# A change to a kernel

A Trainium2 kernel in Tile. Each change is traced through the code before it is run; then its result is given, and at the end why.

## The inputs

From the reference program:

~~~python
D_MODEL = 1024
BATCH = 1
SEQ = 256
DEPTH = 2
D_MIX = D_MODEL
HEAD_DIM = 64
RET_HEADS = 4
RET_WIDTH = RET_HEADS * HEAD_DIM
RET_CHUNK = 128
ROPE_BASE = 10000.0
NSA_HEADS = 8
NSA_KV_HEADS = 2
NSA_GROUP = NSA_HEADS // NSA_KV_HEADS
NSA_WIDTH = NSA_HEADS * HEAD_DIM
NSA_KV_WIDTH = NSA_KV_HEADS * HEAD_DIM
CMP_LEN = 32
CMP_STRIDE = 16
SEL_LEN = 64
N_SELECT = 16
WINDOW = 512
NSA_QBLOCK = 64
N_BRANCH = 3
FORCE_SCORE = 1.0e4
LRU_WIDTH = D_MIX - RET_WIDTH - NSA_WIDTH
LRU_BLOCKS = 4
LRU_BLOCK_DIM = LRU_WIDTH // LRU_BLOCKS
CONV_WIDTH = 4
LRU_C = 8.0
DEEPNORM_ALPHA = (2.0 * DEPTH) ** 0.25
DEEPNORM_BETA = (8.0 * DEPTH) ** -0.25
LN_EPS = 1e-5
IN_SIZES = (RET_WIDTH,) * 4 + (NSA_WIDTH,) + (NSA_KV_WIDTH,) * 6 + (NSA_WIDTH, NSA_HEADS * N_BRANCH, LRU_WIDTH, LRU_WIDTH)
D_IN = sum(IN_SIZES)
IN_SPLIT_POINTS = tuple(int(v) for v in np.cumsum(IN_SIZES)[:-1])
N_MIXERS = 2
DSW_GROUPS = ((128, 1), (512, 4), (2048, 16))
DSW_N_GROUPS = len(DSW_GROUPS)
def setup_inputs(seed=0):
    out = dict(first_inputs(seed))
    for name, value in second_inputs(seed + 1).items():
        if name != "x":
            out[name + "_2"] = value
    return out
def setup_inputs(seed=0):
    import zlib
    import numpy as np
    out = dict(_drawn_inputs(seed))
    spreads = {}
    factors = {'nsa_cmp_pos': 4.6,
     'lru_conv_b': 4.727,
     'lru_b_a': 8.0,
     'lru_b_x': 8.0,
     'norm_mix_2': 6.167,
     'norm_ffn_2': 3.516,
     'a_q_gain_2': 8.0,
     'a_k_gain_2': 8.0,
     'b_q_gain_2': 8.0,
     'b_k_gain_2': 8.0}
    for name, (base, spread) in spreads.items():
        noise = np.random.default_rng([zlib.crc32(name.encode()), seed]).standard_normal(out[name].shape)
        drawn = base * np.exp(spread * noise) if base else spread * noise
        out[name] = __import__('jax').numpy.asarray(drawn.astype(out[name].dtype))
    for name, factor in factors.items():
        out[name] = (out[name] * factor).astype(out[name].dtype)
    return out
~~~

## The kernel

This version passes the check below. Parts that the changes do not touch are left out, as marked.

~~~python
import math
from contextlib import ExitStack
import numpy as np
import concourse.bass as bass
import concourse.tile as tile
from concourse import mybir
F32 = mybir.dt.float32
F32R = mybir.dt.float32r
AF = mybir.ActivationFunctionType
OP = mybir.AluOpType
AX = mybir.AxisListType
S, D, DEPTH, DFF = 256, 1024, 2, 4096
ALPHA = (2.0 * DEPTH) ** 0.25
LN_EPS, RMS_EPS = 1e-5, 1e-6
NEG = -1e30
BIG = 3.0e38
NSA_C0 = 1024
REL_BUCKETS, REL_MAX = 32, 2048
def _pair(c0):
    return np.concatenate([np.r_[c0 + 64 * r:c0 + 64 * r + 64, c0 + 64 * (4 + r):c0 + 64 * (4 + r) + 64]
                           for r in range(4)])
def _chunks():
    r8 = list(range(8))
    halves = (r8[:4], r8[4:])
    ng, nq = _pair(2304), _pair(1024)
# ... lines 26 to 64 left out
CHUNKS = _chunks()
# ... lines 66 to 69 left out
W_TOTAL = _o
T_COS, T_SIN, T_NSIN = 0, 64, 128
T_VT, T_CM, T_DEC, T_MASK, T_BD = 192, 240, 272, 1296, 1552
T_N = 1560
P_POS, P_CW, P_CB, P_BA, P_BX, P_LAM, P_GAIN, P_G = 0, 128, 144, 148, 152, 156, 160, 164
P_N = 196
def _wrow(name, l, r):
    if name == "w_out" and 2 <= r < 6:
        return _pair(256)[(r - 2) * 128:(r - 1) * 128]
    return np.arange(r * 128, r * 128 + 128)
def _pack_weights(inp):
    w = np.empty(W_TOTAL, np.float32)
    for k, (a, l, rows, cols) in CHUNKS.items():
        off, nk, n = OFFS[k]
        m = 64 * nk * n
        for i in range(2):
            r = np.stack([_wrow(a, l, x) for x in rows[i * nk // 2:(i + 1) * nk // 2]], axis=1)
            w[off + i * m:off + i * m + m] = np.asarray(inp[a])[l][r.reshape(-1)][:, cols].reshape(-1)
    return w
# ... lines 89 to 116 left out
def _bucket(dist):
    n = np.maximum(dist, 0)
    nf = np.maximum(n, 1).astype(np.float32)
    half = REL_BUCKETS // 2
    large = half + (np.log(nf / np.float32(half)) / np.float32(math.log(REL_MAX / half))
                    * np.float32(REL_BUCKETS - half)).astype(np.int32)
    return np.where(n < half, n, np.minimum(large, REL_BUCKETS - 1))
def _onehot():
    m = np.arange(256)
    parts = [(2 * (127 - m) + 1, 1, 128), (2 * (127 - m), 1, 128), (2 * (127 - m) - 1, 1, 128),
             (2 * (127 - m), 4, 512), (2 * (127 - m), 16, 2048), (255 - np.arange(384), 1, 2048)]
    cols = []
    for d, dilation, window in parts:
        o = np.zeros((33, len(d)), np.float32)
        ok = (d >= 0) & (d <= window) & (d % dilation == 0)
        o[np.where(ok, _bucket(d), 32), np.arange(len(d))] = 1.0
        cols.append(o)
    return np.concatenate(cols, axis=1)
# ... lines 135 to 178 left out
    def __init__(self, halves, per, n):
        self.halves, self.per, self.n = halves, per, n
    def of(self, k, part):
        i, j = divmod(k, self.per)
        return self.halves[i][part][:, j * self.n:(j + 1) * self.n]
    def h(self, k):
        return self.of(k, 0)
    def l(self, k):
        return self.of(k, 1)
BANKS = {"acc": 2, "o": 1, "s": 3, "t": 2}
OUT_TAGS = ('acc', 'acc', 'o', 't')
EARLY = (0,)
HYB = [
    ("s A1.0 A1.1 turn.1 turn.0 ksw tab A3.0 A3.1 kvc cmp nq0 A2.0 lx A2.1 nq1 br.1 br.0 ret brt.1 brt.0 "
     "conv1 retn conv0 a2.1 rett a3.0 a1.1 ng0 lg a0.1 a3.1 lru ng1 O0.0 y1 a2.0 a1.0 y3 a0.0 y2 O1.0 O2.0 "
     "x O0.1 [ O3.0 S0 O2.1 O1.1 R0.0 O3.1 R0.1 ] S1 R1.0 R1.1"),
    ("A1.0 A3.0 A1.1 kvc nq1 nq0 A3.1 A2.0 turn.0 A2.1 turn.1 cmp ret retn ksw br.0 br.1 brt.0 a3.0 a0.0 "
     "brt.1 a2.0 rett a0.1 [ ng0 ] a1.0 a1.1 lx conv1 conv0 lg lru y2 a2.1 ng1 a3.1 O0.0 O2.0 y3 O3.0 y1 "
     "O1.0 O2.1 x S0 O1.1 O0.1 R0.0 O3.1 S1 R0.1 R1.0 R1.1")]
DSW = ("k0.0 b0 q0.0 b1 b3 q0.1 k0.1 q1.0 v0.0 v0.1 k1.0 k1.1 b2 q1.1 q3.0 q3.1 q2.0 v1.0 v1.1 q2.1 a0.1 "
    "k2.0 a0.0 a1.1 v2.0 k2.1 k3.0 k3.1 a1.0 v2.1 a2.0 v3.0 a2.1 v3.1 a3.0 a3.1 O0.0 [ O1.0 O1.1 R0.1 "
    "R0.0 O0.1 R1.0 R1.1 ]")
MOBA = ("b0 b1 q1.0 q0.0 q1.1 v1 a1.0.0 q0.1 v0 a1.0.1 a1.1.1 b2 q2.0 a0.1.1 a1.1.0 a0.0.0 a0.1.0 q2.1 a0.0.1 "
    "q3.0 v2 a2.0.1 a2.0.0 q3.1 b3 v3 a2.1.0 a3.1.0 a2.1.1 O0.0 a3.0.0 a3.0.1 O2.0 O1.0 O3.0 a3.1.1 R0.0 "
    "O2.1 O1.1 O3.1 O0.1 [ R0.1 R1.0 ] R1.1")
FFN = " ".join(["E r U1 U2"] + [f"D{c}.0 D{c}.1" + (f" U{c + 3}" if c < 13 else "") for c in range(14)]
               + ["D14.0 D15.0 [ D14.1 R0.0 D15.1 R0.1 ] R1.0 R1.1"])
FFN = [FFN, FFN]
TLSIM = True
APART = (False, True)
LN_ACT = (False, False)
W_BUFS = 8
R_BUFS = 3
WARM = 48
E2_BUFS = 5
Y_BUFS = 4
QT_BUFS = 4
V_BUFS = 3
PR_BUFS = 4
PT_BUFS = 3
PR2_BUFS = 5
PT2_BUFS = 5
LONG_BUFS = 4
def body(ctx, tc, a, out, stop=None):
    nc = tc.nc
    V, A, T, G = nc.vector, nc.scalar, nc.tensor, nc.gpsimd
    wts = a["wts"]
    cst = ctx.enter_context(tc.tile_pool(name="cst", bufs=1))
    wp = ctx.enter_context(tc.tile_pool(name="wp", bufs=3))
    ap_ = ctx.enter_context(tc.tile_pool(name="act", bufs=1))
    sp = ctx.enter_context(tc.tile_pool(name="small", bufs=3))
    ctx1 = ctx.enter_context(ExitStack())
    one = ctx1.enter_context(tc.tile_pool(name="block1", bufs=1))
    ps = ctx.enter_context(tc.tile_pool(name="ps", bufs=4, space=bass.MemoryType.PSUM))
    dr = ctx.enter_context(tc.tile_pool(name="dr", bufs=1, space=bass.MemoryType.DRAM))
    def e2(name="e2"):
        return ap_.tile([128, 512], F32, name=name, tag="e2", bufs=E2_BUFS)
    def bank(tag, name):
        return ps.tile([128, 512], F32, name=name, tag=tag, bufs=BANKS[tag])
    def small(n, name):
        return sp.tile([128, n], F32, name=name, tag=name)
    def load_half(key, i, pieces=1):
        off, nk, n = OFFS[key]
        m = nk // 2 * n
        h = wp.tile([128, 1024], F32R, name="wh", tag="wh", bufs=W_BUFS)
        l = wp.tile([128, 1024], F32R, name="wl", tag="wl", bufs=W_BUFS)
        rt = wp.tile([128, 1024], F32, name="wr", tag="wr", bufs=R_BUFS)
        w = m // pieces
        for c in range(0, m, w):
            raw = rt[:, c:c + w]
            nc.sync.dma_start(raw, bass.AP(tensor=wts.tensor, offset=wts.offset + off + i * 128 * m + c,
                                           ap=[[m, 128], [1, w]]))
            split(h[:, c:c + w], l[:, c:c + w], raw)
        return h, l
    def load(key):
        off, nk, n = OFFS[key]
        return Chunk([load_half(key, i) for i in range(2)], nk // 2, n)
    def mm3(o, sh, sl, mh, ml, start, stop):
        T.matmul(o, sh, mh, start=start, stop=False)
        T.matmul(o, sh, ml, start=False, stop=False)
        T.matmul(o, sl, mh, start=False, stop=stop)
    def new_xT():
        return (ap_.tile([128, 8, S], F32R, name="xh", tag="xh"), ap_.tile([128, 8, S], F32R, name="xl", tag="xl"))
    def split(h, l, src):
        A.activation(h, src, AF.Copy)
        V.tensor_tensor(l, src, h.bitcast(F32), op=OP.subtract)
    zero = cst.tile([128, 128], mybir.dt.bfloat16, name="zero")
# ... lines 266 to 277 left out
    ident = cst.tile([128, 128], F32, name="ident")
    tab = one.tile([128, T_N], F32, name="tab")
    par = cst.tile([128, P_N], F32, name="par")
# ... lines 281 to 283 left out
    xn = [cst.tile([128, D], F32, name=f"xn{t}") for t in range(2)]
    rel = cst.tile([33, 24], F32, name="rel")
    mask = tab[:, T_MASK:T_MASK + 256]
    nhalf = cst.tile([128, 16], F32, name="nhalf")
    G.memset(nhalf, -0.5)
    bias_d = dr.tile([8, 1280], F32, name="bias_d")
    bias_m = dr.tile([16, 384], F32, name="bias_m")
    sp4 = cst.tile([128, 4], F32, name="sp4")
    nsp4 = cst.tile([128, 4], F32, name="nsp4")
    hb = cst.tile([128, 8], F32, name="hb")
    gains = cst.tile([128, 2], F32, name="gains")
    def behind(dst, src):
        G.tensor_copy(dst[:1, :1], src[:1, :1])
    def tables(src):
        behind(tab[:, T_DEC:], src)
        nc.sync.dma_start(tab[:, T_DEC:], a["tab"][:, 128 + T_DEC:])
    def setup():
        lam = par[:, P_LAM:P_LAM + 4]
        V.tensor_scalar(hb, par[:, P_BA:P_BA + 8], 0.5, None, op0=OP.mult)
        nlam, e, z, z2, s_ = (small(4, n) for n in ("nlam", "lame", "lamz", "lamz2", "lams"))
        V.tensor_scalar(nlam, lam, -1.0, None, op0=OP.mult)
        V.tensor_tensor(e, lam, nlam, op=OP.min)
        A.activation(e, e, AF.Exp)
        V.tensor_scalar(z, e, 2.0, None, op0=OP.add)
        V.reciprocal(z, z)
        V.tensor_tensor(z, z, e, op=OP.mult)
        V.tensor_tensor(z2, z, z, op=OP.mult)
# ... lines 311 to 314 left out
        V.tensor_tensor(s_, s_, z, op=OP.mult)
        V.tensor_scalar(nlam, nlam, 0.0, 4.0, op0=OP.max, op1=OP.mult)
        V.scalar_tensor_tensor(sp4, s_, 8.0, nlam, op0=OP.mult, op1=OP.add)
# ... lines 318 to 322 left out
    def biases(_):
        nc.sync.dma_start(rel, a["rel"])
        for c, n, h, m, dst in ((0, 512, 0, 8, bias_d[:, :512]), (512, 256, 0, 8, bias_d[:, 512:768]),
# ... lines 326 to 333 left out
            nc.sync.dma_start(dst, b_sb[:m, :n])
    def bias_rows(dst, src, row):
        n, w = dst.shape[1:]
        step = src.shape[1] if w == 256 else 256
        src = src[row:row + 1, :]
        for b in range(4):
            nc.sync.dma_start(dst[32 * b:32 * b + 32],
                              bass.AP(tensor=src.tensor, offset=src.offset + 96 - 32 * b,
                                      ap=[[1, 32], [step, n], [1, w]]))
        V.stream_shuffle(dst, dst, [31 - i for i in range(32)])
    def a_proj(chunks, out_, t, parity=False):
        ks = [(c, k) for c in chunks for k in range(2 * c.per)]
        q = slice(t, S, 2) if parity else slice(t * 128, t * 128 + 128)
        for i, (c, k) in enumerate(ks):
            mm3(out_, xh[:, i, q], xl[:, i, q], c.h(k), c.l(k), i == 0, i == len(ks) - 1)
    def b_proj(c, j, o):
        for k in range(8):
            q = slice(j * 128, j * 128 + 128)
            T.matmul(o, c.h(k)[:, q], xh[:, k], start=k == 0, stop=False)
            T.matmul(o, c.h(k)[:, q], xl[:, k], start=False, stop=False)
            T.matmul(o, c.l(k)[:, q], xh[:, k], start=False, stop=k == 7)
    def b_pair(key, name):
        c = load(key)
        o = bank("acc", name)
        for j in range(2):
            b_proj(c, j, o[:, j * 256:(j + 1) * 256])
        return o
    def rpow(o, v, n):
        G.tensor_tensor(o, v, nhalf[:, :n], op=OP.pow)
    def new_y():
        return (ap_.tile([128, 2, S], F32R, name="yh", tag="yh", bufs=Y_BUFS),
                ap_.tile([128, 2, S], F32R, name="yl", tag="yl", bufs=Y_BUFS))
    def accumulators():
        x = [bank(t, "o") for t in OUT_TAGS]
        return [x[:2], x[2:]]
    def out_steps(keys, ys):
# ... lines 370 to 385 left out
        return os_, {f"O{i}.{t}": (lambda i=i, t=t: part(i, t)) for i in range(n) for t in range(2)}
    def run(steps, order):
        with ExitStack() as s:
            for x in order.split():
                if x == "[":
                    s.enter_context(tc.manual_schedule(engines={T.engine}))
                elif x == "]":
                    s.close()
                else:
                    steps.pop(x)()
        assert not steps, steps
    def softmax_unit(scores, width, adds, gate=None, apart=False):
        ng = len(adds)
        pr = pool.tile([128, 512], F32, name="pr", tag="pr", bufs=PR_BUFS if pool is one else PR2_BUFS)
        nm, dn = small(4, "anm"), small(4, "adn")
        groups = [slice(i * width, i * width + width) for i in range(ng)]
        c, i, s0, s, row = 0, 0, 0, None, None
        for q, *ops, n in scores:
            if s is None or (apart and q.base_partition() != row):
                s, s0, row = bank("s", "as"), c, q.base_partition()
            if len(ops) == 1:
                T.matmul(s[:, c - s0:c - s0 + n], q, ops[0], start=True, stop=True)
            else:
                mm3(s[:, c - s0:c - s0 + n], q, *ops, True, True)
            c += n
            while i < ng and groups[i].stop <= c:
                x, y, m = pr[:, groups[i]], s[:, groups[i].start - s0:groups[i].stop - s0], adds[i]
                if len(m.shape) == 3:
                    x, y = (z.rearrange("p (b c) -> p b c", b=2) for z in (x, y))
                V.tensor_tensor_reduce(x, y, m, -1.0, BIG, OP.add, OP.min, nm[:, i:i + 1])
                i += 1
        for i, g in enumerate(groups):
            A.activation(pr[:, g], pr[:, g], AF.Exp, scale=-1.0, bias=nm[:, i:i + 1], accum_out=dn[:, i:i + 1])
        V.reciprocal(dn[:, :ng], dn[:, :ng])
        if gate is not None:
            V.tensor_tensor(dn[:, :ng], dn[:, :ng], gate, op=OP.mult)
        for i, g in enumerate(groups):
            V.tensor_scalar(pr[:, g], pr[:, g], dn[:, i:i + 1], None, op0=OP.mult)
        pt = pool.tile([128, 512], F32, name="pt", tag="pt", bufs=PT_BUFS if pool is one else PT2_BUFS)
        tp = bank("t", "atp")
        for j in range(0, c, 128):
            T.transpose(tp[:, j:j + 128], pr[:, j:j + 128], ident)
        A.activation(pt[:, :c], tp[:, :c], AF.Copy)
        return pt
    pool = one
    def hybrid(l, nxt, before):
        nonlocal xh, xl
        ys = [new_y() for _ in range(4)]
        qkT = one.tile([128, 4, S], F32, name="qkT", tag="qkT", bufs=1)
        qh, ql = (one.tile([128, 4, S], F32R, name=n, tag=n, bufs=1) for n in ("qh", "ql"))
        kh, kl = (one.tile([128, 2, S], F32R, name=n, tag=n, bufs=1) for n in ("kh", "kl"))
        v = one.tile([128, 2, 256], F32, name="nv", tag="nv", bufs=1)
        rv = one.tile([128, 2, 256], F32, name="rv", tag="rv", bufs=1)
        rg, vcb, *att = (one.tile([128, 2, S], F32, name=n, tag="long", bufs=LONG_BUFS)
                         for n in ("rg", "vcb", "att", "att"))
        vcb = vcb.rearrange("p k s -> p (k s)")
        pcT = one.tile([128, S], F32, name="pcT", tag="pcT", bufs=1)
        kch, kcl = (one.tile([128, 32], F32R, name=n, tag=n, bufs=1) for n in ("kch", "kcl"))
        mem, w, gate = {}, {}, [None] * 2
        if l == 0:
            w["A1"] = first
        def proj(n, t, cols):
            if n not in w:
                w[n] = [load((n, l, i)) for i in (0, 1)]
            o = bank("acc", n + "o")
            a_proj(w[n], o[:, :cols], t)
            return o
# ... lines 453 to 464 left out
        def turned(t):
            t1 = mem.pop(("rot", t))
            tp = bank("t", "rtp")
            for j in range(4):
                T.transpose(tp[:, j * 128:(j + 1) * 128], t1[:, j * 128:(j + 1) * 128], ident)
            A.activation(qkT[:, :, t * 128:t * 128 + 128], tp.rearrange("p (j s) -> p j s", j=4), AF.Copy)
        def ret_values(t):
            o = proj("A2", t, 512)
            A.activation(rv[:, t], o[:, :256], AF.Copy)
            A.activation(rg[:, t], o[:, 256:], AF.Tanh, scale=0.5)
            V.scalar_tensor_tensor(rg[:, t], rg[:, t], 1.0, o[:, 256:], op0=OP.add, op1=OP.mult)
        def nsa_values(t):
            o = proj("A3", t, 280)
            A.activation(v[:, t], o[:, :256], AF.Copy)
            g = gate[t] = small(24, "gate")
            A.activation(g, o[:, 256:280], AF.Tanh, scale=0.5)
            V.scalar_tensor_tensor(g, g, 1.0, tab[:, T_VT + 24 * t:T_VT + 24 * t + 24], op0=OP.add, op1=OP.mult)
        def cmp_rows():
            cw = mem["cw"] = []
            for kv in range(2):
                cw.append(one.tile([128, 1024], F32, name="cw", tag="big", bufs=2))
# ... lines 486 to 489 left out
            for j in range(2):
                t2 = e2("t2")
                pos = par[:, P_POS + 64 * l + 32 * j:P_POS + 64 * l + 32 * j + 32].rearrange("p (b c) -> p b c", b=2)
                for g in range(2):
                    ks = o[g * 64:g * 64 + 64, j * 256:(j + 1) * 256]
                    for b in range(2):
                        src = bass.AP(tensor=ks.tensor, offset=ks.offset + b, ap=[ks.ap[0], [2, 16], [16, 15]])
                        V.tensor_tensor(t2[b * 64:b * 64 + 64, :480].rearrange("p (c g n) -> p c g n", g=2, n=15)[:, :, g],
                                        src, pos[g * 64:g * 64 + 64, b, :, None].to_broadcast([64, 16, 15]), op=OP.add)
                t2s.append(t2)
        def keys():
            o = b_pair(("B", l, "ksw"), "ksw")
            split(*(x.rearrange("p b s -> p (b s)") for x in (kh, kl)), o)
        def queries(i):
            o = b_pair(("B", l, f"nq{i}"), "nq")
            hi, lo = (x[:, 2 * i:2 * i + 2].rearrange("p j s -> p (j s)") for x in (qh, ql))
            A.activation(hi, o, AF.Copy, scale=0.125)
            V.scalar_tensor_tensor(lo, o, 0.125, hi.bitcast(F32), op0=OP.mult, op1=OP.subtract)
        def ret_sums():
# ... lines 509 to 536 left out
        def ret_turned():
            yn = mem.pop("yn")
            ytp = bank("t", "ytp")
            for t in range(2):
                for j in range(2):
                    T.transpose(ytp[:, j * 256 + t * 128:j * 256 + t * 128 + 128],
                                yn[:, t * 256 + j * 128:t * 256 + j * 128 + 128], ident)
            split(ys[0][0], ys[0][1], ytp.rearrange("p (k s) -> p k s", k=2))
        def compress():
# ... lines 546 to 548 left out
                for kv in range(2):
                    T.matmul(cps[kv * 64:kv * 64 + 64, :30], cw[kv][:, i * 64:i * 64 + 64],
                             t2s[kv][:, i * 30:(i + 1) * 30], start=i == 0, stop=i == 15)
            vcT = one.tile([64, 128], F32, name="vcT", tag="vcT", bufs=1)
            kcb = one.tile([128, 32], F32, name="kcb", tag="kcb", bufs=1)
            G.memset(kcb, 0.0)
            G.memset(vcT, 0.0)
            V.tensor_copy(kcb[:64, 0:15], cps[:64, 0:15])
            V.tensor_copy(kcb[64:, 16:31], cps[:64, 15:30])
# ... lines 558 to 564 left out
        def branch(t):
# ... lines 566 to 569 left out
            pc = mem["pc", t] = one.tile([128, 8, 16], F32, name="pc", tag="pc", bufs=2)
# ... lines 571 to 582 left out
        def branch_turned(t):
            pc = mem.pop(("pc", t))
            pcp = bank("t", "pcp")
            T.transpose(pcp[:, :128], pc.rearrange("p h n -> p (h n)"), ident)
            A.activation(pcT[:, t * 128:t * 128 + 128], pcp[:, :128], AF.Copy)
        def attention(r, t):
            n = 128 * (t + 1)
            q = slice(t * 128, t * 128 + 128)
            hs = range(2)
            sg = [tuple(x[64 * g:64 * g + 64, r, q] for x in (qh, ql))
                  + tuple(x[64 * g:64 * g + 64, :, :n] for x in (kh, kl)) + (2 * n,) for g in hs]
            m = mask[:, 256 - n:]
            if t == 0:
                gt = gate[0].rearrange("p (g r b) -> p g r b", g=2, r=4)[:, :, r, 1:]
                pt = softmax_unit(sg, n, [m] * 4, gt, APART[0])
                pts = [pt[:, :256], pt[:, 256:512]]
            else:
                pts = [softmax_unit(sg[g:g + 1], n, [m] * 2, gate[1][:, 3 * (4 * g + r) + 1:3 * (4 * g + r) + 3])
                       for g in hs]
            op = bank("o", "nop")
            T.matmul(op[:, :128], vcb[:, r * 128:(r + 1) * 128], pcT[:, q], start=True, stop=False)
            for b in range(2):
                for j in range(t + 1):
# ... lines 606 to 610 left out
        def lru_rows():
            bdw = mem["bdw"] = one.tile([128, 512], F32, name="bdw", tag="long", bufs=LONG_BUFS)
            nc.sync.dma_start(bdw, a["bd"][:, l * 512:l * 512 + 512])
            o = b_pair(("B", l, "lx"), "lx")
            lxp = mem["lxp"] = one.tile([128, 2, 260], F32, name="lxp", tag="lxp", bufs=1)
            G.memset(lxp[:, :, :4], 0.0)
            A.activation(lxp[:, :, 4:], o.rearrange("p (j s) -> p j s", j=2), AF.Copy)
            mem["xc"], mem["la"], mem["lt"], mem["li"] = (
                one.tile([128, 512], F32, name=n, tag="lru", bufs=4) for n in ("xc", "la", "lt", "li"))
# ... lines 620 to 638 left out
        def lru():
            xc, la, lt, li = (mem[n] for n in ("xc", "la", "lt", "li"))
            a2 = e2("a2")
            A.activation(a2, la, AF.Square)
            V.scalar_tensor_tensor(lt, a2, 1.0, lt, op0=OP.add, op1=OP.mult)
            A.activation(lt, lt, AF.Sqrt, scale=0.25)
            V.scalar_tensor_tensor(li, li, 1.0, xc, op0=OP.add, op1=OP.mult)
            V.tensor_tensor(li, li, lt, op=OP.mult)
            for j in range(2):
                q = slice(j * 256, j * 256 + 256)
                V.tensor_tensor_scan(lt[:, q], la[:, q], li[:, q], 0.0, op0=OP.mult, op1=OP.add)
        def silu2(n):
            o = b_pair(("B", l, n), n)
            th = mem[n] = one.tile([128, 512], F32, name=n + "t", tag="gt", bufs=3)
            A.activation(th, o, AF.Tanh, scale=0.5)
            V.scalar_tensor_tensor(th, th, 1.0, o, op0=OP.add, op1=OP.mult)
        def gated(n, i):
            th, (yh, yl) = mem.pop(n), (x.rearrange("p k s -> p (k s)") for x in ys[i])
            if i == 1:
                V.scalar_tensor_tensor(th, mem["lt"], 0.5, th, op0=OP.mult, op1=OP.mult)
            else:
                V.tensor_tensor(th, th, att[i - 2].rearrange("p k s -> p (k s)"), op=OP.mult)
            split(yh, yl, th)
        def stats(t):
            if not gb:
                for nme in ("lng", "lnb"):
                    gb.append(one.tile([128, 1024], F32, name="lngb", tag="big", bufs=2))
# ... lines 666 to 689 left out
            mem["norm", t] = nm, rs, sub
        def norm(t, hf):
            q = halves[hf]
            nm, rs, sub = mem["norm", t]
            V.scalar_tensor_tensor(xn[t][:, q], xn[t][:, q], nm, gb[0][:, q], op0=sub, op1=OP.mult)
            V.scalar_tensor_tensor(xn[t][:, q], xn[t][:, q], rs, gb[1][:, q], op0=OP.mult, op1=OP.add)
            transposed(xT, t, hf, nxt)
        halves = [slice(hf * 512, hf * 512 + 512) for hf in range(2)]
        gb, xT = [], []
        os_, steps = out_steps([("O", l, i) for i in range(4)], ys)
        for t in range(2):
# ... lines 701 to 706 left out
            for r in range(4):
                steps[f"a{r}.{t}"] = lambda r=r, t=t: attention(r, t)
        steps |= {"kvc": cmp_rows, "ksw": keys, "ret": ret_sums, "retn": ret_norm, "rett": ret_turned,
                  "cmp": compress, "lx": lru_rows, "lru": lru, "lg": lambda: silu2("lg"),
                  "y1": lambda: gated("lg", 1), "x": lambda: before(att[0][:, 0])}
        if l == 0:
            steps |= {"tab": lambda: tables(kh.bitcast(F32)[:, 0]), "s": setup}
        run(steps, HYB[l])
        xh, xl = xT
    def transposed(xT, t, hf, gi):
        tp = bank("s", "xtp")
        for j in range(4):
            c = hf * 512 + j * 128
            T.transpose(tp[:, j * 128:j * 128 + 128], xn[t][:, c:c + 128], ident)
        h, l = (x[:, 4 * hf:4 * hf + 4, t * 128:t * 128 + 128] for x in xT)
        tv = tp.rearrange("p (j s) -> p j s", j=4)
        if gi is None:
            return split(h, l, tv)
        g = [par[:, P_G + 8 * gi + 4 * hf + j:P_G + 8 * gi + 4 * hf + j + 1] for j in range(4)]
        for j in range(4):
            A.activation(h[:, j], tv[:, j], AF.Copy, scale=g[j])
        for j in range(4):
            V.scalar_tensor_tensor(l[:, j], tv[:, j], g[j], h[:, j].bitcast(F32), op0=OP.mult, op1=OP.subtract)
    def rms(name):
        out_ = []
        for t in range(2):
            sq, ss, r = e2("sq"), small(2, name + "s"), small(1, name)
            for hf in range(2):
                A.activation(sq, xn[t][:, hf * 512:hf * 512 + 512], AF.Square, accum_out=ss[:, hf:hf + 1])
            V.tensor_tensor(r, ss[:, 0:1], ss[:, 1:2], op=OP.add)
            V.tensor_scalar(r, r, 1.0 / D, RMS_EPS, op0=OP.mult, op1=OP.add)
            rpow(r, r, 1)
            out_.append(r)
        return out_
    def head_norm(src, n, r, r2, name):
        ms, sq, o = small(n, name + "ms"), e2("qsq"), e2("qn")
        by = "p (h d) -> p h d"
        A.activation(o[:, :n * 64], src, AF.Copy)
        src = o[:, :n * 64]
        A.activation(sq[:, :n * 64], src, AF.Square)
        V.tensor_reduce(ms, sq[:, :n * 64].rearrange(by, d=64), axis=AX.X, op=OP.add)
        V.tensor_scalar(ms, ms, r2, RMS_EPS, op0=OP.mult, op1=OP.add)
        rpow(ms, ms, n)
        V.tensor_scalar(ms, ms, r, None, op0=OP.mult)
        V.tensor_tensor(o[:, :n * 64].rearrange(by, d=64), src.rearrange(by, d=64),
                        ms[:, :, None].to_broadcast([128, n, 64]), op=OP.mult)
        return o
    def squares(r, name):
        out_ = []
        for t in range(2):
            r2 = small(1, name)
            V.tensor_scalar(r2, r[t], r[t], 1.0 / 64, op0=OP.mult, op1=OP.mult)
            out_.append(r2)
        return out_
    def values(pairs, yh, yl):
        op = bank("o", "aop")
        n = len(pairs[0])
        for i in range(n):
            for hd in range(2):
                T.matmul(op[64 * hd:64 * hd + 64, :128], pairs[hd][i][0], pairs[hd][i][1], start=i == 0, stop=i == n - 1)
        split(yh, yl, op[:, :128])
    def residual_steps(os_, scale, gi):
        xT = []
        def add(t, hf):
            if gi is not None and not xT:
                xT.extend(new_xT())
# ... lines 773 to 782 left out
    def dsw(r, gi):
        nonlocal xh, xl
        ro = []
        def deviations():
            if not ro:
                o = bank("t", "ro")
                for t in range(2):
                    for u in range(2):
                        T.matmul(o[64 * t:64 * t + 64, u:u + 1], ident[:, u::2], r[t], start=True, stop=True)
                rp = small(2, "rp")
                A.activation(rp, o[:, :2], AF.Copy)
                ro.extend([rp[:, 0:1], rp[:, 1:2]])
            return ro
        r2 = squares(r, "r2")
        ys = [new_y() for _ in range(2)]
        mem = {}
        def biased(s):
            mem["b", s] = bias = pool.tile([128, 10, 128], F32, name="bias", tag="bias", bufs=2)
            bias_rows(bias, bias_d, 2 * s)
        def proj(n, s, t):
            if t == 0:
                mem["w", n, s] = [load(("d" + n, s, j)) for j in (0, 1)]
                mem[n, s] = (pool.tile([128, 2, 384], F32, name="dv", tag="v", bufs=V_BUFS) if n == "v" else
                             pool.tile([128, 4, S], F32, name=f"d{n}T", tag="qT", bufs=QT_BUFS))
            o = bank("acc", "d" + n)[:, :384]
            a_proj(mem["w", n, s], o, t, n == "v")
            dst = mem[n, s]
            if n == "v":
                return A.activation(dst[:, t], o, AF.Copy, scale=deviations()[t])
            x = head_norm(o, 6, r[t], r2[t], "d")
            tp = bank("t", "dtp")
            for j in range(3):
                T.transpose(tp[:, j * 128:j * 128 + 128], x[:, j * 128:j * 128 + 128], ident)
            A.activation(dst.rearrange("p g (u s) -> p g u s", u=2)[:, :3, :, t * 64:t * 64 + 64],
                         tp[:, :384].rearrange("p (j i u) -> p j u i", j=3, u=2),
                         AF.Copy, scale=gains[:, 0:1] if n == "q" else 1.0)
        def attend(s, t):
            bias, qT, kT, v = (mem[x, s] for x in "bqkv")
            yh, yl = ys[s // 2]
            q = slice(t * 128, t * 128 + 128)
            pairs = []
            for hd in range(2):
                b = slice(64 * hd, 64 * hd + 64)
                x = bias[:, 5 * hd:5 * hd + 5].rearrange("p b c -> p (b c)")
                x = bass.AP(tensor=x.tensor, offset=x.offset + 128 * (1 - t), ap=[x.ap[0], [256 + 128 * t, 2], [1, 256]])
                pt = softmax_unit([(qT[b, 0, q], kT[b, 0], 256), (qT[b, 1, q], kT[b, 1, q], 128),
                                   (qT[b, 2, q], kT[b, 2, q], 128)], 512, [x])
                pairs.append([(v[:, u, 128 * g + 64 * hd:128 * g + 64 * hd + 64], pt[:, 128 * j:128 * j + 128])
                              for j, (u, g) in enumerate(((0, 0), (1, 0), (t, 1), (t, 2)))])
            values(pairs, yh[:, s % 2, t::2], yl[:, s % 2, t::2])
        os_, steps = out_steps([("do", j) for j in range(2)], ys)
        for s in range(4):
            steps[f"b{s}"] = lambda s=s: biased(s)
            for t in range(2):
                steps |= {f"{n}{s}.{t}": lambda n=n, s=s, t=t: proj(n, s, t) for n in "qkv"}
                steps[f"a{s}.{t}"] = lambda s=s, t=t: attend(s, t)
        xT, more = residual_steps(os_, None, gi)
        run(steps | more, DSW)
        if xT:
            xh, xl = xT
    def moba(r, gi):
# ... lines 844 to 846 left out
        mem = {}
        def biased(s):
            mem["b", s] = bias = pool.tile([128, 4, 256], F32, name="mbias", tag="bias", bufs=2)
            bias_rows(bias, bias_m, 4 * s)
        def proj(s, t):
            if t == 0:
                mem["w", s] = [load(("mqk", s, j)) for j in (0, 1)]
                mem["q", s] = pool.tile([128, 4, S], F32, name="mqT", tag="qT", bufs=QT_BUFS)
            o = bank("acc", "mqk")
            a_proj(mem["w", s], o, t)
            qT = mem["q", s]
            x = head_norm(o, 8, r[t], r2[t], "m")
            tp = bank("t", "mtp")
            for j in range(4):
                T.transpose(tp[:, j * 128:j * 128 + 128], x[:, j * 128:j * 128 + 128], ident)
            tv = tp.rearrange("p (j s) -> p j s", j=4)
            q = slice(t * 128, t * 128 + 128)
            A.activation(qT[:, 0:2, q], tv[:, 0:2], AF.Copy, scale=gains[:, 1:2])
            A.activation(qT[:, 2:4, q], tv[:, 2:4], AF.Copy)
        def mv(s):
            v = mem["v", s] = pool.tile([128, 2, 384], F32, name="mv", tag="v", bufs=V_BUFS)
            c = load(("mv", s))
            o = bank("acc", "mv")
            for t in range(2):
                a_proj([c], o[:, t * 256:t * 256 + 256], t)
                A.activation(v[:, t, :256], o[:, t * 256:t * 256 + 256], AF.Copy, scale=r[t])
        def attend(s, p, t):
            bias, qT, v = (mem[x, s] for x in "bqv")
            yh, yl = ys[s]
            n = 128 * (t + 1)
            q = slice(t * 128, t * 128 + 128)
            pt = softmax_unit([(qT[64 * hd:64 * hd + 64, p, q], qT[64 * hd:64 * hd + 64, 2 + p, :n], n)
                               for hd in range(2)], n, [bias[:, 2 * p + hd, 256 - n:] for hd in range(2)],
                              None, APART[1])
            pairs = [[(v[:, j, 128 * p + 64 * hd:128 * p + 64 * hd + 64],
                       pt[:, hd * n + j * 128:hd * n + j * 128 + 128]) for j in range(t + 1)]
                     for hd in range(2)]
            values(pairs, yh[:, p, q], yl[:, p, q])
        os_, steps = out_steps([("mo", j) for j in range(4)], ys)
# ... lines 886 to 895 left out
    def ffn(i, gi):
        nonlocal xh, xl
        os_ = accumulators()
        hid, w2 = {}, {}
        def up(c):
            w = load(("f1", i, c))
            yh, yl = hid[c] = new_y()
            o = bank("s", "f1")
            for j in range(2):
                b_proj(w, j, o[:, j * 256:j * 256 + 256])
            z = e2("fz")
            A.activation(z, o, AF.Relu)
            V.tensor_tensor(z, z, z, op=OP.mult)
            split(yh.rearrange("p k s -> p (k s)"), yl.rearrange("p k s -> p (k s)"), z)
        def up_early(cs):
            ws = [load(("f1", i, c)) for c in cs]
            for c in cs:
                hid[c] = new_y()
            for t in range(2):
                q = slice(t * 128, t * 128 + 128)
                for c, w in zip(cs, ws):
                    o = bank("s", "f1")
                    a_proj([w], o[:, :256], t)
                    z = e2("fz")
                    A.activation(z[:, :256], o[:, :256], AF.Relu)
                    V.tensor_tensor(z[:, :256], z[:, :256], z[:, :256], op=OP.mult)
                    tp = bank("t", "ftp")
                    for j in range(2):
                        T.transpose(tp[:, j * 128:j * 128 + 128], z[:, j * 128:j * 128 + 128], ident)
                    split(hid[c][0][:, :, q], hid[c][1][:, :, q], tp[:, :256].rearrange("p (j s) -> p j s", j=2))
        def down(c, t):
            yh, yl = hid[c]
            w = w2[c]
            q = slice(t * 128, t * 128 + 128)
            for hf in range(2):
                for k in range(2):
                    x = slice(hf * 512, hf * 512 + 512)
                    mm3(os_[t][hf], yh[:, k, q], yl[:, k, q], w.h(k)[:, x], w.l(k)[:, x],
                        c == 0 and k == 0, c == 15 and k == 1)
        def down_step(c, t):
            if c not in w2:
                w2[c] = load(("f2", i, c))
            down(c, t)
        def norms():
            for x in rms("r"):
                q = small(1, "fr2")
                V.tensor_tensor(q, x, x, op=OP.mult)
                r2.append(q)
        r2 = []
        xT, steps = residual_steps(os_, r2, gi)
        steps |= {"E": lambda: up_early(EARLY), "r": norms}
        steps |= {f"U{c}": lambda c=c: up(c) for c in range(16) if c not in EARLY}
        steps |= {f"D{c}.{t}": lambda c=c, t=t: down_step(c, t) for c in range(16) for t in range(2)}
        run(steps, FFN[i])
        if xT:
            xh, xl = xT
    def dump():
        for t in range(2):
            nc.sync.dma_start(out[t * 128:t * 128 + 128, :], xn[t])
    def load_x(src):
        for t in range(2):
            behind(xn[t], src)
            nc.sync.dma_start(xn[t], a["xn"][t])
# ... lines 959 to 962 left out
    if stop == 2:
        return dump()
    ctx1.close()
    pool = ctx.enter_context(tc.tile_pool(name="block2", bufs=1, reuse_waits="tile"))
    dsw(rms("r"), 1 if stop != 3 else None)
    if stop == 3:
        return
    ffn(0, 2 if stop != 4 else None)
    if stop == 4:
        return
    moba(rms("r"), 3 if stop != 5 else None)
    if stop == 5:
        return
    ffn(1, None)
def build(arrays, stop=None):
    import concourse.bacc as bacc
    nc = bacc.Bacc("TRN2", target_bir_lowering=False, num_devices=1)
    aps = {n: nc.dram_tensor("in_" + n, x.shape, mybir.dt.from_np(x.dtype), kind="ExternalInput").ap()
           for n, x in arrays.items()}
    out = nc.dram_tensor("out_0", (S, D), F32, kind="ExternalOutput").ap()
    with tile.TileContext(nc, schedule_with_timeline_sim=TLSIM) as tc:
        with ExitStack() as ctx:
            body(ctx, tc, aps, out, stop)
    return nc
def kernel(**inputs):
    from concourse.bass_utils import run_bass_kernel_spmd
    arrays = _pack(inputs)
    nc = build(arrays)
    r = run_bass_kernel_spmd(nc, [{"in_" + n: x for n, x in arrays.items()}], core_ids=[0])
    return r.results[0]["out_0"].reshape(1, S, D)
~~~

## The check

Each version is built for the chip and then run in the instruction-level simulator with its race detector on. The run must end, and the outputs must be finite and agree with the reference within bounds. A version can fail by a data race, a semaphore race, a deadlock, NaN or inf, wrong values, a read of memory that it has not written, or a refusal by the build. The simulator fills memory that was never written with NaN and refuses most reads of bytes that still belong to an earlier tile. Tile gives a tile its slot at its first write; tiles of one tag take their slots in the order in which the code first writes them, while other ready work may be reordered; a deadlock over slots is found when the kernel is built.

## Change 1, to the kernel above

~~~diff
--- before.py
+++ after.py
@@ -205,16 +205,14 @@
                + ["D14.0 D15.0 [ D14.1 R0.0 D15.1 R0.1 ] R1.0 R1.1"])
 FFN = [FFN, FFN]
 TLSIM = True
-APART = (False, True)
 LN_ACT = (False, False)
 W_BUFS = 8
 R_BUFS = 3
 WARM = 48
 E2_BUFS = 5
 Y_BUFS = 4
-QT_BUFS = 4
 V_BUFS = 3
-PR_BUFS = 4
+PR_BUFS = 3
 PT_BUFS = 3
 PR2_BUFS = 5
 PT2_BUFS = 5
@@ -229,12 +227,19 @@
     sp = ctx.enter_context(tc.tile_pool(name="small", bufs=3))
     ctx1 = ctx.enter_context(ExitStack())
     one = ctx1.enter_context(tc.tile_pool(name="block1", bufs=1))
-    ps = ctx.enter_context(tc.tile_pool(name="ps", bufs=4, space=bass.MemoryType.PSUM))
+    ctxp = ctx.enter_context(ExitStack())
+    ps = ctxp.enter_context(tc.tile_pool(name="ps", bufs=4, space=bass.MemoryType.PSUM))
     dr = ctx.enter_context(tc.tile_pool(name="dr", bufs=1, space=bass.MemoryType.DRAM))
     def e2(name="e2"):
         return ap_.tile([128, 512], F32, name=name, tag="e2", bufs=E2_BUFS)
+    banks = BANKS
     def bank(tag, name):
-        return ps.tile([128, 512], F32, name=name, tag=tag, bufs=BANKS[tag])
+        return ps.tile([128, 512], F32, name=name, tag=tag, bufs=banks[tag])
+    def new_banks(use):
+        nonlocal ps, banks
+        ctxp.close()
+        ps = ctxp.enter_context(tc.tile_pool(name="ps", bufs=4, space=bass.MemoryType.PSUM, reuse_waits="tile"))
+        banks = use
     def small(n, name):
         return sp.tile([128, n], F32, name=name, tag=name)
     def load_half(key, i, pieces=1):
@@ -394,26 +399,17 @@
                 else:
                     steps.pop(x)()
         assert not steps, steps
-    def softmax_unit(scores, width, adds, gate=None, apart=False):
-        ng = len(adds)
+    def softmax_unit(scores, width, gate=None):
+        ng = len(scores)
         pr = pool.tile([128, 512], F32, name="pr", tag="pr", bufs=PR_BUFS if pool is one else PR2_BUFS)
         nm, dn = small(4, "anm"), small(4, "adn")
         groups = [slice(i * width, i * width + width) for i in range(ng)]
-        c, i, s0, s, row = 0, 0, 0, None, None
-        for q, *ops, n in scores:
-            if s is None or (apart and q.base_partition() != row):
-                s, s0, row = bank("s", "as"), c, q.base_partition()
-            if len(ops) == 1:
-                T.matmul(s[:, c - s0:c - s0 + n], q, ops[0], start=True, stop=True)
-            else:
-                mm3(s[:, c - s0:c - s0 + n], q, *ops, True, True)
-            c += n
-            while i < ng and groups[i].stop <= c:
-                x, y, m = pr[:, groups[i]], s[:, groups[i].start - s0:groups[i].stop - s0], adds[i]
-                if len(m.shape) == 3:
-                    x, y = (z.rearrange("p (b c) -> p b c", b=2) for z in (x, y))
-                V.tensor_tensor_reduce(x, y, m, -1.0, BIG, OP.add, OP.min, nm[:, i:i + 1])
-                i += 1
+        c = ng * width
+        for i, (y, m) in enumerate(scores):
+            x = pr[:, groups[i]]
+            if len(m.shape) == 3:
+                x = x.rearrange("p (b c) -> p b c", b=2)
+            V.tensor_tensor_reduce(x, y, m, -1.0, BIG, OP.add, OP.min, nm[:, i:i + 1])
         for i, g in enumerate(groups):
             A.activation(pr[:, g], pr[:, g], AF.Exp, scale=-1.0, bias=nm[:, i:i + 1], accum_out=dn[:, i:i + 1])
         V.reciprocal(dn[:, :ng], dn[:, :ng])
@@ -427,13 +423,27 @@
             T.transpose(tp[:, j:j + 128], pr[:, j:j + 128], ident)
         A.activation(pt[:, :c], tp[:, :c], AF.Copy)
         return pt
+    def halves_split(h, l, src, axis):
+        for hd in range(2):
+            b = slice(64 * hd, 64 * hd + 64)
+            x = (b,) + (slice(None),) * axis + (hd,)
+            A.activation(h[x], src[b], AF.Copy)
+        for hd in range(2):
+            b = slice(64 * hd, 64 * hd + 64)
+            x = (b,) + (slice(None),) * axis + (hd,)
+            V.tensor_tensor(l[x], src[b], h[x].bitcast(F32), op=OP.subtract)
+    def zeroed(x, axis):
+        for hd in range(2):
+            G.memset(x[(slice(64 - 64 * hd, 128 - 64 * hd),) + (slice(None),) * axis + (hd,)].bitcast(F32), 0.0)
     pool = one
+    kz = [one.tile([128, 2, 2, S], F32R, name=n, tag=n, bufs=1) for n in ("kh", "kl")]
+    for x in kz:
+        zeroed(x, 0)
     def hybrid(l, nxt, before):
         nonlocal xh, xl
         ys = [new_y() for _ in range(4)]
         qkT = one.tile([128, 4, S], F32, name="qkT", tag="qkT", bufs=1)
         qh, ql = (one.tile([128, 4, S], F32R, name=n, tag=n, bufs=1) for n in ("qh", "ql"))
-        kh, kl = (one.tile([128, 2, S], F32R, name=n, tag=n, bufs=1) for n in ("kh", "kl"))
         v = one.tile([128, 2, 256], F32, name="nv", tag="nv", bufs=1)
         rv = one.tile([128, 2, 256], F32, name="rv", tag="rv", bufs=1)
         rg, vcb, *att = (one.tile([128, 2, S], F32, name=n, tag="long", bufs=LONG_BUFS)
@@ -499,7 +509,7 @@
                 t2s.append(t2)
         def keys():
             o = b_pair(("B", l, "ksw"), "ksw")
-            split(*(x.rearrange("p b s -> p (b s)") for x in (kh, kl)), o)
+            halves_split(*kz, o.rearrange("p (b s) -> p b s", b=2), 0)
         def queries(i):
             o = b_pair(("B", l, f"nq{i}"), "nq")
             hi, lo = (x[:, 2 * i:2 * i + 2].rearrange("p j s -> p (j s)") for x in (qh, ql))
@@ -549,7 +559,7 @@
                 for kv in range(2):
                     T.matmul(cps[kv * 64:kv * 64 + 64, :30], cw[kv][:, i * 64:i * 64 + 64],
                              t2s[kv][:, i * 30:(i + 1) * 30], start=i == 0, stop=i == 15)
-            vcT = one.tile([64, 128], F32, name="vcT", tag="vcT", bufs=1)
+            vcT = e2("vcT")[:64, :128]
             kcb = one.tile([128, 32], F32, name="kcb", tag="kcb", bufs=1)
             G.memset(kcb, 0.0)
             G.memset(vcT, 0.0)
@@ -589,16 +599,22 @@
             n = 128 * (t + 1)
             q = slice(t * 128, t * 128 + 128)
             hs = range(2)
-            sg = [tuple(x[64 * g:64 * g + 64, r, q] for x in (qh, ql))
-                  + tuple(x[64 * g:64 * g + 64, :, :n] for x in (kh, kl)) + (2 * n,) for g in hs]
             m = mask[:, 256 - n:]
             if t == 0:
                 gt = gate[0].rearrange("p (g r b) -> p g r b", g=2, r=4)[:, :, r, 1:]
-                pt = softmax_unit(sg, n, [m] * 4, gt, APART[0])
+                s = bank("s", "as")
+                mm3(s.rearrange("p (g b n) -> p g b n", g=2, b=2), qh[:, r, q], ql[:, r, q],
+                    *(x[:, :, :, :128] for x in kz), True, True)
+                pt = softmax_unit([(s[:, n * i:n * i + n], m) for i in range(4)], n, gt)
                 pts = [pt[:, :256], pt[:, 256:512]]
             else:
-                pts = [softmax_unit(sg[g:g + 1], n, [m] * 2, gate[1][:, 3 * (4 * g + r) + 1:3 * (4 * g + r) + 3])
-                       for g in hs]
+                pts = []
+                for g in hs:
+                    s = bank("s", "as")
+                    mm3(s.rearrange("p (b n) -> p b n", b=2), qh[:, r, q], ql[:, r, q], *(x[:, g] for x in kz),
+                        True, True)
+                    pts.append(softmax_unit([(s[:, n * i:n * i + n], m) for i in range(2)], n,
+                                            gate[1][:, 3 * (4 * g + r) + 1:3 * (4 * g + r) + 3]))
             op = bank("o", "nop")
             T.matmul(op[:, :128], vcb[:, r * 128:(r + 1) * 128], pcT[:, q], start=True, stop=False)
             for b in range(2):
@@ -710,11 +726,12 @@
                   "cmp": compress, "lx": lru_rows, "lru": lru, "lg": lambda: silu2("lg"),
                   "y1": lambda: gated("lg", 1), "x": lambda: before(att[0][:, 0])}
         if l == 0:
-            steps |= {"tab": lambda: tables(kh.bitcast(F32)[:, 0]), "s": setup}
+            steps |= {"tab": lambda: tables(kz[0].bitcast(F32)[:64, 0, 0]), "s": setup}
         run(steps, HYB[l])
         xh, xl = xT
     def transposed(xT, t, hf, gi):
-        tp = bank("s", "xtp")
+        tp = (bank("s", "xtp") if banks["s"] > 1 or hf == 0 else
+              ps.tile([128, 2, 512], F32, name="xtp", tag="as", bufs=1)[:, 0])
         for j in range(4):
             c = hf * 512 + j * 128
             T.transpose(tp[:, j * 128:j * 128 + 128], xn[t][:, c:c + 128], ident)
@@ -738,6 +755,16 @@
             rpow(r, r, 1)
             out_.append(r)
         return out_
+    def new_q():
+        return [pool.tile([128, 3, S], F32R, name=n, tag=n, bufs=2) for n in ("aqh", "aql")]
+    def new_keys(shape):
+        x = [pool.tile(shape, F32R, name=n, tag=n, bufs=2) for n in ("akh", "akl")]
+        for y in x:
+            zeroed(y, len(shape) - 3)
+        return x
+    def scaled_split(h, l, src, g):
+        A.activation(h, src, AF.Copy, scale=g)
+        V.scalar_tensor_tensor(l, src, g, h.bitcast(F32), op0=OP.mult, op1=OP.subtract)
     def head_norm(src, n, r, r2, name):
         ms, sq, o = small(n, name + "ms"), e2("qsq"), e2("qn")
         by = "p (h d) -> p h d"
@@ -803,7 +830,7 @@
             if t == 0:
                 mem["w", n, s] = [load(("d" + n, s, j)) for j in (0, 1)]
                 mem[n, s] = (pool.tile([128, 2, 384], F32, name="dv", tag="v", bufs=V_BUFS) if n == "v" else
-                             pool.tile([128, 4, S], F32, name=f"d{n}T", tag="qT", bufs=QT_BUFS))
+                             new_q() if n == "q" else new_keys([128, 3, 2, 2, 128]))
             o = bank("acc", "d" + n)[:, :384]
             a_proj(mem["w", n, s], o, t, n == "v")
             dst = mem[n, s]
@@ -813,20 +840,27 @@
             tp = bank("t", "dtp")
             for j in range(3):
                 T.transpose(tp[:, j * 128:j * 128 + 128], x[:, j * 128:j * 128 + 128], ident)
-            A.activation(dst.rearrange("p g (u s) -> p g u s", u=2)[:, :3, :, t * 64:t * 64 + 64],
-                         tp[:, :384].rearrange("p (j i u) -> p j u i", j=3, u=2),
-                         AF.Copy, scale=gains[:, 0:1] if n == "q" else 1.0)
+            c = slice(t * 64, t * 64 + 64)
+            if n == "q":
+                for u in range(2):
+                    scaled_split(*(x.rearrange("p g (u s) -> p g u s", u=2)[:, :3, u, c] for x in dst),
+                                 tp[:, :384].rearrange("p (j i u) -> p j u i", j=3, u=2)[:, :, u], gains[:, 0:1])
+            else:
+                halves_split(*(x[:, :, :, :, c] for x in dst), tp[:, :384].rearrange("p (j i u) -> p j u i", j=3, u=2), 2)
         def attend(s, t):
-            bias, qT, kT, v = (mem[x, s] for x in "bqkv")
+            bias, (qh, ql), (kh, kl), v = (mem[x, s] for x in "bqkv")
             yh, yl = ys[s // 2]
             q = slice(t * 128, t * 128 + 128)
             pairs = []
+            sc = ps.tile([128, 2, 2, 2, 128], F32, name="as", tag="as", bufs=1)
+            mm3(sc[:, 0], qh[:, 0, q], ql[:, 0, q], *(x[:, 0].rearrange("p u h c -> p h u c") for x in (kh, kl)),
+                True, True)
+            for g in (1, 2):
+                mm3(sc[:, 1, :, g - 1], qh[:, g, q], ql[:, g, q], kh[:, g, t], kl[:, g, t], True, True)
             for hd in range(2):
-                b = slice(64 * hd, 64 * hd + 64)
                 x = bias[:, 5 * hd:5 * hd + 5].rearrange("p b c -> p (b c)")
                 x = bass.AP(tensor=x.tensor, offset=x.offset + 128 * (1 - t), ap=[x.ap[0], [256 + 128 * t, 2], [1, 256]])
-                pt = softmax_unit([(qT[b, 0, q], kT[b, 0], 256), (qT[b, 1, q], kT[b, 1, q], 128),
-                                   (qT[b, 2, q], kT[b, 2, q], 128)], 512, [x])
+                pt = softmax_unit([(sc[:, :, hd].rearrange("p b u c -> p b (u c)"), x)], 512)
                 pairs.append([(v[:, u, 128 * g + 64 * hd:128 * g + 64 * hd + 64], pt[:, 128 * j:128 * j + 128])
                               for j, (u, g) in enumerate(((0, 0), (1, 0), (t, 1), (t, 2)))])
             values(pairs, yh[:, s % 2, t::2], yl[:, s % 2, t::2])
@@ -851,18 +885,18 @@
         def proj(s, t):
             if t == 0:
                 mem["w", s] = [load(("mqk", s, j)) for j in (0, 1)]
-                mem["q", s] = pool.tile([128, 4, S], F32, name="mqT", tag="qT", bufs=QT_BUFS)
+                mem["q", s] = new_q()
+                mem["k", s] = new_keys([128, 2, 2, S])
             o = bank("acc", "mqk")
             a_proj(mem["w", s], o, t)
-            qT = mem["q", s]
             x = head_norm(o, 8, r[t], r2[t], "m")
             tp = bank("t", "mtp")
             for j in range(4):
                 T.transpose(tp[:, j * 128:j * 128 + 128], x[:, j * 128:j * 128 + 128], ident)
             tv = tp.rearrange("p (j s) -> p j s", j=4)
             q = slice(t * 128, t * 128 + 128)
-            A.activation(qT[:, 0:2, q], tv[:, 0:2], AF.Copy, scale=gains[:, 1:2])
-            A.activation(qT[:, 2:4, q], tv[:, 2:4], AF.Copy)
+            scaled_split(*(x[:, :2, q] for x in mem["q", s]), tv[:, 0:2], gains[:, 1:2])
+            halves_split(*(x[:, :, :, q] for x in mem["k", s]), tv[:, 2:4], 1)
         def mv(s):
             v = mem["v", s] = pool.tile([128, 2, 384], F32, name="mv", tag="v", bufs=V_BUFS)
             c = load(("mv", s))
@@ -871,13 +905,14 @@
                 a_proj([c], o[:, t * 256:t * 256 + 256], t)
                 A.activation(v[:, t, :256], o[:, t * 256:t * 256 + 256], AF.Copy, scale=r[t])
         def attend(s, p, t):
-            bias, qT, v = (mem[x, s] for x in "bqv")
+            bias, (qh, ql), k, v = (mem[x, s] for x in "bqkv")
             yh, yl = ys[s]
             n = 128 * (t + 1)
             q = slice(t * 128, t * 128 + 128)
-            pt = softmax_unit([(qT[64 * hd:64 * hd + 64, p, q], qT[64 * hd:64 * hd + 64, 2 + p, :n], n)
-                               for hd in range(2)], n, [bias[:, 2 * p + hd, 256 - n:] for hd in range(2)],
-                              None, APART[1])
+            sc = bank("s", "as")
+            mm3(sc[:, :2 * n].rearrange("p (h n) -> p h n", h=2), qh[:, p, q], ql[:, p, q],
+                *(x[:, p, :, :n] for x in k), True, True)
+            pt = softmax_unit([(sc[:, n * hd:n * hd + n], bias[:, 2 * p + hd, 256 - n:]) for hd in range(2)], n)
             pairs = [[(v[:, j, 128 * p + 64 * hd:128 * p + 64 * hd + 64],
                        pt[:, hd * n + j * 128:hd * n + j * 128 + 128]) for j in range(t + 1)]
                      for hd in range(2)]
@@ -964,9 +999,11 @@
         return dump()
     ctx1.close()
     pool = ctx.enter_context(tc.tile_pool(name="block2", bufs=1, reuse_waits="tile"))
+    new_banks(BANKS | {"s": 1})
     dsw(rms("r"), 1 if stop != 3 else None)
     if stop == 3:
         return
+    new_banks(BANKS)
     ffn(0, 2 if stop != 4 else None)
     if stop == 4:
         return
~~~

### Trace

1. Hunks in order.
 - Constants: `APART` and `QT_BUFS` go, and `PR_BUFS` becomes 3.
 - `ps` gets its own stack `ctxp`. `new_banks` closes it and reopens it with another `banks` map.
 - `softmax_unit` takes ready score APs. `halves_split` and `zeroed` are new.
 - `kz` replaces the block1 `kh`, `kl` with [128,2,2,256] tiles. `keys()` writes them.
 - `vcT` moves into tag `e2`.
 - `attention` uses 128-row score matmuls against `kz`. `tables` takes a `kz` view.
 - `transposed` takes tag `as` when `s` has one bank and hf is 1.
 - `new_q` (tags `aqh`, `aql`), `new_keys` (`akh`, `akl`), each bufs=2, and `scaled_split` are new.
 - dsw `proj` and `attend` use them, plus tag `as`, bufs=1. moba does the same with tag `s`.
 - `new_banks(BANKS | {"s": 1})` stands before dsw and `new_banks(BANKS)` before `ffn(0)`.

2. PSUM total in dsw. acc 2 + o 1 + s 1 + t 2 = 6. The tile [128,2,2,2,128] F32 is 4096 bytes, so 2 banks, and the total is 8. The xtp form [128,2,512] is also 4096 bytes. Eight banks are exactly filled.

3. SBUF. Block1 changes by +4096 (`kz`) − 2048 (`pr`) − 512 (`vcT`) = +1536 bytes. The total with the other pools rests on partly omitted allocations, so it cannot be formed. In block2 the old `qT` was 4·4096 = 16384. The new tags take 2·2·3072 + 2·2·6144 = 36864. Adding pr 10240, pt 10240, bias 10240 and v 9216 gives 76800. The printed block1 tiles sum to about 78300, and block2 follows block1's close. No overflow is shown.

4. Are the zero halves on the right axis? `zeroed(x, 0)` clears rows 64..127 of `x[:, 0]` and rows 0..63 of `x[:, 1]`. `halves_split(*kz, ..., 0)` fills the complement from `o` with shape [64,2,256]. For [128,3,2,2,128], `len(shape) - 3` is 2, so index 3 (the head) is chosen. For [128,2,2,S] it is 1. Every byte read by `kh[:, g, t]` is either zeroed or copied. For l=1 the same `kz` tile is rewritten only in its live halves, so the zeros persist.

5. Contraction. With q rows holding both heads and the other head's key rows at 0, a 128-row product gives each head its own score. Hybrid t=0 writes 2·2·128 = 512 columns; t=1 writes 2·256 = 512; dsw `sc[:, 0]` writes 512. Each fits one bank.

6. Two starts in one bank: `sc[:, 1, :, g - 1]` for g=1 and then g=2. The Trainium skill's PSUM page says that `first_mm` clears bits and not data over the bank. The g=1 triple has issued its `stop` before g=2 starts, and matmuls complete in order, so g=1's sums survive.

7. Operands: `V.tensor_tensor(l[x], src[b], h[x]...)` has one PSUM and one SBUF input. Memsets on G go to SBUF only. The `tables` source `[:64, 0, 0]` is [64,256], written by `keys()`, which precedes `tab` in `HYB[0]`.

8. Slots in dsw. The order begins `k0.0 b0 q0.0 b1 b3 q0.1 k0.1 q1.0 v0.0 v0.1 k1.0 k1.1 b2 q1.1 q3.0 q3.1 q2.0 v1.0 v1.1 q2.1 a0.1 k2.0 a0.0 a1.1 v2.0 k2.1 k3.0 k3.1 a1.0`. First writes of `aqh` are therefore q0, q1, q3, q2 over 2 slots. q3 needs q0's release. q2 needs q1's, because q3 is read only in a3.

9. Does q3 block? `scaled_split` for q3.0 and q3.1 reads their `dtp` tiles. Both banks of tag `t` hold those until q0 is released. q0's last readers are the score matmuls of a0.1 and a0.0, which need tag `as` and not `t`. a0.1's scores take `as`, and two reduces move them into pr 1 and pr 2. a0.0 then takes `as`, with pr 3 and pr 4. `anm` and `adn` (3 slots) turn over through Exp and the scaling, which need no `t`. So q0 is released, and the q3 `dtp` tiles drain. No cycle here.

10. Next, q2.0 and q2.1. Their `dtp` tiles precede a0.1's `atp` in the code, so they are first written before it. v1 takes no `t` tile, since `deviations` made its `ro` at v0.0. The two `t` banks are now q2.0's and q2.1's. Both are read only by `scaled_split` into q2's tile, which has no slot until a1.1 and a1.0 have both issued their score matmuls on q1.

11. Can a1.1 and a1.0 issue them without `t`? a1.1 takes `as` after a0.0's reduces. Its reduce for hd=0 writes pr 5, and its reduce for hd=1 needs pr 6. `PR2_BUFS = 5`, so one of pr 1..4 must be released. The last reader of pr 1 is `T.transpose(tp[:, j:j + 128], pr[:, j:j + 128], ident)` into `bank("t", "atp")` of a0.1. The other pr tiles wait on later `atp` tiles of the same tag. Both `t` banks are held by the q2 tiles.

12. Could a1.0 pass a1.1? Tag `as` has bufs=1 and its tiles are first written in code order. a1.0's `sc` waits for a1.1's `sc`, which stays live until its hd=1 reduce has pr 6. The cycle is closed: q2 slot → a1.0 scores → `as` → pr 6 → a0.1 `atp` → a `t` bank → q2 slot.

13. Why did the old count not close it? `qT` had 4 slots shared by q and k: k0, q0, q1, k1, with q3 fifth and q2 sixth. Releasing k0 and q0 after the a0 scores gave both slots, so q2 did not wait on q1. Only pr 1..4 were needed before `t` was free. The split into rings of 2 adds the dependency on a1.

14. moba, briefly: q2 waits on q1's last scores in a1.1.0, while q2.0's `mtp` holds one `t` bank. The other serves a0.1.1 and a1.1.0 in turn, and q2.1 comes after those in the order. No cycle is shown there.

15. Weighing: the arithmetic, the zero halves and the bank counts hold. The cycle in steps 10 to 12 depends on slot counts and the order string alone, so reordering ready work does not open it. The forecast is a slot deadlock in dsw, found when the kernel is built.

Verdict before the run: it deadlocks (chance of passing: 7 in 100).

### Result

The version deadlocked.

~~~text
DeadlockException: Deadlock detected!
Tile akh_4709 (needed by I-4711, InstMemset from kernel.py::437) is waiting for a slot of tag 'akh' (without tag= or offset=, a tile's tag is its name) of pool 'block2' (bufs=2); all of that tag's slots are held by akh_3929, akh_4444.
Tile akl_4710 (needed by I-4713, InstMemset from kernel.py::437) is waiting for a slot of tag 'akl' (without tag= or offset=, a tile's tag is its name) of pool 'block2' (bufs=2); all of that tag's slots are held by akl_3930, akl_4445.
Tile aqh_4206 (needed by I-4247, InstActivation from kernel.py::766) is waiting for a slot of tag 'aqh' (without tag= or offset=, a tile's tag is its name) of pool 'block2' (bufs=2); all of that tag's slots are held by aqh_3776, aqh_4094.
Tile atp_4389 (needed by I-4390, InstMatmult from kernel.py::423) is waiting for a slot of tag 't' of pool 'ps' (bufs=2); all of that tag's slots are held by dtp_4243, dtp_4363.
Tile bias_4021 (needed by I-4022, InstDMACopy from kernel.py::345) is waiting for a slot of tag 'bias' (without tag= or offset=, a tile's tag is its name) of pool 'block2' (bufs=2); all of that tag's slots are held by bias_3654, bias_3660.
Tile pr_4566 (needed by I-4569, InstCustomDveAnt from kernel.py::412) is waiting for a slot of tag 'pr' (without tag= or offset=, a tile's tag is its name) of pool 'block2' (bufs=5); all of that tag's slots are held by pr_4381, pr_4395, pr_4503, pr_4517, pr_4552.
Tile as_4801 (needed by I-4802, InstMatmult from kernel.py::262) is waiting for a slot of tag 'as' (without tag= or offset=, a tile's tag is its name) of pool 'ps' (bufs=1); all of that tag's slots are held by as_4542.
Tile dv_4949 (needed by I-4975, InstActivation from kernel.py::838) is waiting for a slot of tag 'v' of pool 'block2' (bufs=3); all of that tag's slots are held by dv_3845, dv_4275, dv_4615.
[cut]
~~~

## Trying a fix

Steps 10 to 12 found it: `aqh_4206` is q2, `atp_4389` is a0.1's tile behind `dtp_4243` and `dtp_4363`, and `pr_4566` stops `as_4542`; the message is cut. Reordering `DSW` needs no bytes; `MOBA` also places `q2.0` before slot-releasing `a1.1.0`.

~~~diff
--- before.py
+++ after.py
@@ -196,8 +196,8 @@
      "brt.1 a2.0 rett a0.1 [ ng0 ] a1.0 a1.1 lx conv1 conv0 lg lru y2 a2.1 ng1 a3.1 O0.0 O2.0 y3 O3.0 y1 "
      "O1.0 O2.1 x S0 O1.1 O0.1 R0.0 O3.1 S1 R0.1 R1.0 R1.1")]
-DSW = ("k0.0 b0 q0.0 b1 b3 q0.1 k0.1 q1.0 v0.0 v0.1 k1.0 k1.1 b2 q1.1 q3.0 q3.1 q2.0 v1.0 v1.1 q2.1 a0.1 "
-    "k2.0 a0.0 a1.1 v2.0 k2.1 k3.0 k3.1 a1.0 v2.1 a2.0 v3.0 a2.1 v3.1 a3.0 a3.1 O0.0 [ O1.0 O1.1 R0.1 "
+DSW = ("k0.0 b0 q0.0 b1 q0.1 k0.1 q1.0 v0.0 v0.1 k1.0 k1.1 q1.1 v1.0 v1.1 a0.1 a0.0 b2 q2.0 q2.1 "
+    "k2.0 k2.1 a1.1 v2.0 a1.0 v2.1 b3 q3.0 q3.1 k3.0 k3.1 a2.0 v3.0 a2.1 v3.1 a3.0 a3.1 O0.0 [ O1.0 O1.1 R0.1 "
     "R0.0 O0.1 R1.0 R1.1 ]")
-MOBA = ("b0 b1 q1.0 q0.0 q1.1 v1 a1.0.0 q0.1 v0 a1.0.1 a1.1.1 b2 q2.0 a0.1.1 a1.1.0 a0.0.0 a0.1.0 q2.1 a0.0.1 "
+MOBA = ("b0 b1 q1.0 q0.0 q1.1 v1 a1.0.0 q0.1 v0 a1.0.1 a1.1.1 a0.1.1 a1.1.0 b2 q2.0 a0.0.0 a0.1.0 q2.1 a0.0.1 "
     "q3.0 v2 a2.0.1 a2.0.0 q3.1 b3 v3 a2.1.0 a3.1.0 a2.1.1 O0.0 a3.0.0 a3.0.1 O2.0 O1.0 O3.0 a3.1.1 R0.0 "
     "O2.1 O1.1 O3.1 O0.1 [ R0.1 R1.0 ] R1.1")
~~~

In the new `DSW`, q2, k2 and b2 follow both a0 steps, and q3, k3 and b3 follow both a1 steps. Each slot wait then points to earlier code, so the cycle cannot form. At most two weight pairs are open, which fills `W_BUFS = 8` without exceeding it, and SBUF and PSUM totals stay unchanged. The remaining risks are the unprinted output steps, the reopened PSUM pools and numerical faults that the failed build never reached. Chance of passing: 82 in 100.

The patched version passed the check.

The run confirms that the patched version builds and passes the check; it was not run on a chip. The patch cures the fault and keeps the rings of two. It gives up placing `b3`, `b2` and the q3 and q2 projections before a0 in the order; the bias ring of two, held by b0 and b1, did not let `b3` or `b2` write before the a0 scores in any case. The `MOBA` hunk is not shown to be needed, because no run tested it alone, and step 14 found no cycle in the old order.

## Why change 1 failed

Tiles of one tag are first written in code order, by the stated Tile behaviour. So the steps that release a slot must be able to run while the step that waits for the slot holds its PSUM banks. The shared ring of four protected q2: it could take a slot that the a0 scores released, without waiting for a1.

On a chip. The build stops while the instructions are being ordered, so no program exists and nothing reaches a chip.

The trace in hindsight. The forecast was right, and steps 10 to 12 decided it. The recounts hold: 36864 for the new rings, 76800 for the listed block2 tiles, and q2 sixth in the old `qT` ring. Step 3 left the total with the other pools open because of left-out allocations; the patched version built, so the space sufficed. The trace passed over the bias ring and the new key rings, whose waits are printed too but follow from the same cycle. Step 14's clean reading of the old moba order was not put to a run, because the patched version moves `b2` and `q2.0` there.

To carry over. When one shared tile ring is split into smaller rings by kind, replay the step order against each new ring: check whether a step that waits for a slot already holds slots or PSUM banks that the release of that slot needs, directly or through other rings.
